# A change to a kernel

A Trainium2 kernel in Tile. Each change is traced through the code before it is run; then its result is given, and at the end why.

## The inputs

From the reference program:

~~~python
D_MODEL = 1024
BATCH = 1
SEQ = 128
DEPTH = 2
DEC_BATCH = 1
DEC_SEQ = 512
PAST_LEN = 128
GRID_W = 64
F_GROUPS = 4
F_GROUP_W = 128
F_W = F_GROUPS * F_GROUP_W
CONV_W = 512
CONV_K = 31
N_HEADS = 8
QK_NOPE = 64
QK_ROPE = 32
V_DIM = 64
QK_DIM = QK_NOPE + QK_ROPE
Q_LORA = 384
KV_LORA = 256
ROPE_BASE = 10000.0
Q_BLOCK = 128
N_BRANCH = 3
IN_COLS = F_W + 2 * CONV_W + Q_LORA + KV_LORA + QK_ROPE
D_FF = 2816
FFN_K = 3
EPS = 1e-6
kernel_name = 'hybrid_fourier_conformer_mla_prefix_dit'
~~~

The reference program's inputs, by name, type and shape:

~~~text
x_prompt: float32 [1, 128, 1024]
x_sample: float32 [1, 512, 1024]
cache_ckv: float32 [1, 2, 128, 256]
cache_krope: float32 [1, 2, 128, 32]
c: float32 [1, 1024]
c_ctx: float32 [1024]
ada_w: float32 [2, 1024, 6144]
ada_b: float32 [2, 6144]
norm1_g: float32 [2, 1024]
norm2_g: float32 [2, 1024]
w_in: float32 [2, 1024, 2208]
w_gate: float32 [2, 1024, 3072]
b_gate: float32 [2, 3072]
w_fourier: float32 [2, 512, 1024]
conv_dw: float32 [2, 31, 512]
conv_dw_b: float32 [2, 512]
conv_ln_g: float32 [2, 512]
conv_ln_b: float32 [2, 512]
w_conv_out: float32 [2, 512, 1024]
q_norm_g: float32 [2, 384]
w_q_up: float32 [2, 384, 768]
kv_norm_g: float32 [2, 256]
w_kv_up: float32 [2, 256, 1024]
qk_q_g: float32 [2, 96]
qk_k_g: float32 [2, 96]
w_mla_out: float32 [2, 512, 1024]
w_out: float32 [2, 1024, 1024]
ffn_up: float32 [2, 1024, 5632]
ffn_dw: float32 [2, 3, 5632]
ffn_dw_b: float32 [2, 5632]
ffn_down: float32 [2, 2816, 1024]
~~~

## The kernel

This version passes the check below. Parts that the changes do not touch are left out, as marked.

~~~python
# ... lines 1 to 5 stand in the diff
from concourse import mybir
from concourse.masks import make_identity
F32 = mybir.dt.float32
F32R = mybir.dt.float32r
AF = mybir.ActivationFunctionType
ALU = mybir.AluOpType
AX = mybir.AxisListType
DEPTH = 2
D = 1024
NT = 640
# ... lines 16 to 29 left out
PF_SIZES = [
    ("ada_b", 48), ("n1g", 8), ("n2g", 8), ("bg", 24), ("cdw", 124), ("cdb", 4), ("lng", 4), ("lnb", 4),
    ("qng", 3), ("kvng", 2), ("fdw", 132), ("fdb", 44), ("gq", 96), ("gk", 96),
]
PF = {}
_o = 0
for _n, _w in PF_SIZES:
    PF[_n] = (_o, _w)
    _o += _w
# ... lines 39 to 55 stand in the diff
        for m in range(3):
            kmajor("ql", l, m, 8, 128)
        for h in range(2):
            for k in range(2):
                plan.append((("kvu", l, h, k), 512, True))
# ... lines 61 to 68 stand in the diff
        for m in range(4):
            kmajor("f", l, m, 8, 128)
        for h in range(2):
            for kind in ("SC", "CS")[h]:
                plan.append(((kind, l, 0, h), 516, True))
# ... lines 74 to 94 stand in the diff
            j0 += n
    return plan
def load_groups(plan):
    groups = []
    cur, w = [], 0
    for i, (key, width, split) in enumerate(plan):
        if cur and (w + width > LOAD or plan[cur[0]][2] != split):
            groups.append((cur, w))
            cur, w = [], 0
        cur.append(i)
        w += width
    groups.append((cur, w))
    return groups
class Stream:
    def __init__(self, tc, pool, ws, look):
        self.tc, self.nc, self.pool, self.ws = tc, tc.nc, pool, ws
        self.plan = stream_plan()
        self.groups = load_groups(self.plan)
        self.where = {}
        off = 0
        for gi, (members, w) in enumerate(self.groups):
            c = 0
            for i in members:
                self.where[i] = (gi, c)
                c += self.plan[i][1]
        self.offs = []
        off = 0
        for members, w in self.groups:
            self.offs.append(off)
# ... lines 124 to 133 left out
            t = self.pool.tile([128, LOAD], F32, tag="raw", name=f"raw{self.next_load}", bufs=3)
# ... lines 135 to 140 left out
    def _ready_to(self, i):
        nc = self.nc
        while self.next_ready <= i and self.next_ready < len(self.plan):
# ... lines 144 to 146 left out
            key, w, split = self.plan[j]
            raw = self.loaded[gi]
            if split:
                hi = self.pool.tile([128, CH], F32R, tag="whi", name=f"whi{j}")
                lo = self.pool.tile([128, CH], F32R, tag="wlo", name=f"wlo{j}")
                nc.scalar.copy(hi[:, :w], raw[:, c : c + w])
# ... lines 153 to 159 left out
    def get(self, *key):
        assert self.plan[self.pos][0] == key, (self.plan[self.pos][0], key)
# ... lines 162 to 164 left out
        last = i
        while last + 1 < len(self.plan) and last < i + self.look and self.plan[last + 1][2]:
            last += 1
        self._ready_to(last)
        return self.ready.pop(i)
class Kern:
    def __init__(self, tc, ctx, A, O):
        self.tc, self.nc, self.ctx, self.A, self.O = tc, tc.nc, ctx, A, O
        nc = self.nc
        E = ctx.enter_context
        self.cst = E(tc.tile_pool(name="cst", bufs=1))
        self.lay = E(tc.tile_pool(name="lay", bufs=1))
# ... lines 177 to 183 stand in the diff
    def nm(self, s):
# ... lines 185 to 191 stand in the diff
        return self.tc.tile_pool(name=self.nm(name), bufs=bufs, side="left", reuse_waits="tile")
    def xt(self, w=NT, dt=F32, name="x"):
        return self.xp.tile([128, NT], dt, tag="x", name=self.nm(name))
    @staticmethod
    def v2(p, n=320):
        return p.rearrange("p (a b) -> p a b", a=2)[:, :, :n]
    @staticmethod
    def halves(t):
        return t.rearrange("p (a b) -> p a b", a=2)
    def setup(self):
# ... lines 202 to 205 left out
        for k in range(KT):
            t = self.xt()
            nc.sync.dma_start(out=t, in_=A["xT"][:, k, :])
            self.x.append(t)
        self.ident = c.tile([128, 128], F32, name="ident")
        make_identity(nc, self.ident)
# ... lines 212 to 215 left out
        self.pf = c.tile([128, DEPTH, NPF], F32, name="pf")
# ... lines 217 to 221 left out
        th = c.tile([128, 8, 2], F32, name="cth")
        nc.scalar.activation(th, cc, AF.Tanh, scale=0.5)
        nc.vector.scalar_tensor_tensor(th, th, 1.0, cc, op0=ALU.add, op1=ALU.mult)
        self.cpad = c.tile([128, 8, 32], F32, name="cpad")
        nc.gpsimd.memset(self.cpad, 0.0)
        nc.vector.tensor_scalar(self.cpad[:, :, 0:2], th, 0.5, None, op0=ALU.mult)
    def par(self, l, name):
# ... lines 229 to 239 stand in the diff
                nc.tensor.matmul(
# ... lines 241 to 249 stand in the diff
        dst = self.mods[l][:, g * 16 : (g + 1) * 16, :].rearrange("p (j b) v -> p j b v", j=4)
# ... lines 251 to 256 stand in the diff
        t = tmp("rt")
        pv = self.v2(p, w)
        yv, tv = self.halves(y), self.halves(t)
        nc.scalar.activation(yv, pv, AF.Ln, scale=1.0 / n, bias=self.eps[:, 0:1])
        nc.scalar.activation(yv, yv, AF.Exp, scale=-0.5)
        nc.vector.scalar_tensor_tensor(tv, yv, -0.5 / n, yv, op0=ALU.mult, op1=ALU.mult)
        nc.vector.scalar_tensor_tensor(tv, pv, n * EPS, tv, op0=ALU.add, op1=ALU.mult)
        nc.vector.scalar_tensor_tensor(yv, tv, 1.5, yv, op0=ALU.add, op1=ALU.mult)
        return y
    def rstd_small(self, pool, ss, n, shape, tag):
        nc = self.nc
        y = pool.tile(shape, F32, tag=tag + "y", name=self.nm(tag + "y"))
        t = pool.tile(shape, F32, tag=tag + "t", name=self.nm(tag + "t"))
        nc.scalar.activation(y, ss, AF.Ln, scale=1.0 / n, bias=self.eps[:, 0:1])
        nc.scalar.activation(y, y, AF.Exp, scale=-0.5)
        nc.vector.scalar_tensor_tensor(t, y, -0.5 / n, y, op0=ALU.mult, op1=ALU.mult)
        nc.vector.scalar_tensor_tensor(t, ss, n * EPS, t, op0=ALU.add, op1=ALU.mult)
        nc.vector.scalar_tensor_tensor(y, t, 1.5, y, op0=ALU.add, op1=ALU.mult)
# ... lines 275 to 281 left out
    def sumsq(self, tmp, tiles):
        nc = self.nc
        acc = tmp("sqa")
        for k, t in enumerate(tiles):
            if k == 0:
                nc.scalar.activation(acc, t, AF.Square)
            else:
                s = tmp("sq")
                nc.scalar.activation(s, t, AF.Square)
                nc.vector.tensor_tensor(acc, acc, s, op=ALU.add)
        return acc
    def norm(self, l, which, padded):
        nc = self.nc
        base = 0 if which == 1 else 24
        with self.rpool("nrm") as pool:
            def tmp(n):
                return pool.tile([128, NT], F32, tag="nt", name=self.nm(n), bufs=6)
            acc = self.sumsq(tmp, self.x)
            p = self.psum()
            self.colsum(p, acc)
            rs = self.rstd_big(tmp, p, D)
            Am = self.lay.tile([128, 8, 2], F32, tag=f"A{which}", name=self.nm("A"))
            md = self.mods[l]
            g = self.par(l, "n1g" if which == 1 else "n2g").unsqueeze(2).to_broadcast([128, 8, 2])
            nc.vector.scalar_tensor_tensor(Am, md[:, base + 8 : base + 16, :], 1.0, g, op0=ALU.add, op1=ALU.mult)
            hh, hl = [], []
            segs = ((0, 512, 0), (512, 128, 1))
            for k in range(KT):
                a = self.hp.tile([128, 644], F32R, tag="hh", name=self.nm("hh"))
                b = self.hp.tile([128, 644], F32R, tag="hl", name=self.nm("hl"))
                if padded:
                    for z in (a, b):
                        for c0, c1 in ((0, 1), (513, 514), (642, 644)):
                            nc.gpsimd.memset(z[:, c0:c1].bitcast(F32), 0.0)
                t = tmp("nt")
                for o, n, v in segs:
                    q = o + (0 if not padded else (1 if v == 0 else 2))
                    B = md[:, base + k, v : v + 1]
                    nc.vector.scalar_tensor_tensor(
                        t[:, o : o + n], self.x[k][:, o : o + n], Am[:, k, v : v + 1], rs[:, o : o + n],
                        op0=ALU.mult, op1=ALU.mult,
                    )
                    nc.scalar.activation(a[:, q : q + n], t[:, o : o + n], AF.Identity, bias=B)
                    nc.vector.scalar_tensor_tensor(
                        b[:, q : q + n], t[:, o : o + n], B, a[:, q : q + n].bitcast(F32),
                        op0=ALU.add, op1=ALU.subtract,
                    )
                hh.append(a)
                hl.append(b)
        return hh, hl
    def mm3(self, outs, wh, wl, xh, xl, start, stop):
        nc = self.nc
        for i, (w, x) in enumerate(((wh, xh), (wh, xl), (wl, xh))):
# ... lines 335 to 345 left out
                    outs, wh[:, k * M : (k + 1) * M], wl[:, k * M : (k + 1) * M], xh[kk], xl[kk],
                    start and kk == 0, stop and kk == n - 1,
                )
    def split(self, hi, lo, src):
        self.nc.scalar.copy(hi, src)
        self.nc.vector.tensor_tensor(lo, src, hi.bitcast(F32), op=ALU.subtract)
    def layer(self, l):
# ... lines 353 to 360 stand in the diff
                nc.sync.dma_start(out=xd[:, k, :], in_=self.x[k])
            xsrc = xd
# ... lines 363 to 372 stand in the diff
    def attention(self, l, h):
        nc, A, O = self.nc, self.A, self.O
        hh, hl = h
        def xtmp(n):
            return self.xt(name=n)
        gq = self.lay.tile([128, 96], F32, tag="gq", name=self.nm("gq"))
        pgq, pgk = self.par(l, "gq"), self.par(l, "gk")
        sc = 1.0 / math.sqrt(96.0)
        nc.vector.scalar_tensor_tensor(gq[:, 0:64], pgq[:, 0:64], sc, pgk[:, 0:64], op0=ALU.mult, op1=ALU.mult)
        nc.vector.tensor_scalar(gq[:, 64:96], pgq[:, 64:96], sc, None, op0=ALU.mult)
        with self.rpool("qkv") as qv:
# ... lines 384 to 390 stand in the diff
                ca = pp.tile([128, 2, 128], F32, name=self.nm("ca"))
                nc.sync.dma_start(out=ca, in_=A["cckv"][:, l])
                nc.sync.dma_start(out=krt[:, 4, :], in_=A["ckr"][:, l])
                for k in range(2):
                    self.split(ckh[k][:, 512:640], ckl[k][:, 512:640], ca[:, k, :])
                raw = []
                acc = self.xt(name="sqa")
                for m in range(2):
                    p = self.psum()
                    self.gemm(p, l, "kv", m, hh, hl)
                    r = self.xt(name="kvraw")
                    nc.scalar.copy(self.halves(r), self.v2(p))
                    if m == 0:
                        nc.scalar.activation(self.halves(acc), self.v2(p), AF.Square)
                    else:
                        s = self.xt(name="sq")
                        nc.scalar.activation(self.halves(s), self.v2(p), AF.Square)
                        nc.vector.tensor_tensor(acc, acc, s, op=ALU.add)
                    raw.append(r)
                p = self.psum()
# ... lines 411 to 413 left out
                for k in range(2):
                    r = raw[k]
                    nc.vector.scalar_tensor_tensor(r, r, g[:, k : k + 1], rs, op0=ALU.mult, op1=ALU.mult)
                    for o, q, n in ((0, 0, 512), (512, 640, 128)):
                        self.split(ckh[k][:, q : q + n], ckl[k][:, q : q + n], r[:, o : o + n])
                    nc.sync.dma_start(out=O["ckvT"][:, l, k, :], in_=r[:, 512:640])
                p = self.psum()
                self.gemm(p, l, "kr", 0, hh, hl, M=32)
                kr = pp.tile([32, NT], F32, name=self.nm("kr"))
                nc.scalar.copy(self.halves(kr), self.v2(p)[0:32])
                p = self.psum()
                for i in range(5):
                    nc.tensor.transpose(p[:, i * 32 : (i + 1) * 32], kr[:, i * 128 : (i + 1) * 128], self.ident[0:32, 0:32])
                nc.scalar.copy(krt[:, 0:4, :], p[:, 0:128].rearrange("p (i c) -> p i c", i=4))
                nc.scalar.copy(krt[:, 5, :], p[:, 128:160])
                nc.sync.dma_start(out=O["kr"][:, l], in_=krt[:, 5, :])
                ksq = pp.tile([128, 6, 32], F32, name=self.nm("ksq"))
                nc.scalar.activation(ksq, krt, AF.Square)
                kss = pp.tile([128, 6], F32, name=self.nm("kss"))
                nc.vector.tensor_reduce(kss, ksq, axis=AX.X, op=ALU.add)
# ... lines 434 to 465 left out
                for hf in range(2):
                    w = [self.st.get("kvu", l, hf, k) for k in range(2)]
                    for i in range(6):
                        p = self.psum()
                        ts_ = slice(i * 128, (i + 1) * 128)
# ... lines 471 to 477 left out
                        pv = p[:, 0:512].rearrange("p (h c) -> p h c", h=4)
# ... lines 479 to 494 left out
                    nc.vector.tensor_tensor(ssv, ssv, kss.unsqueeze(2).to_broadcast([128, 6, 4]), op=ALU.add)
                    rk = self.rstd_small(pp, ssv, 96, [128, 6, 4], "rk")
                    for i in range(6):
                        kd = kn[i][:, 4 * hf : 4 * hf + 4, :]
                        nc.vector.tensor_tensor(
                            kd[:, :, 0:64], kd[:, :, 0:64], rk[:, i, :].unsqueeze(2).to_broadcast([128, 4, 64]), op=ALU.mult
                        )
                        nc.vector.tensor_tensor(
                            kd[:, :, 64:96], kg[:, i, :].unsqueeze(1).to_broadcast([128, 4, 32]),
                            rk[:, i, :].unsqueeze(2).to_broadcast([128, 4, 32]), op=ALU.mult,
                        )
                for hf in range(2):
                    w = [self.st.get("qu", l, hf, k) for k in range(3)]
                    for i in range(5):
                        p = self.psum()
                        ts_ = slice(i * 128, (i + 1) * 128)
                        for k in range(3):
                            wh, wl = w[k][0][:, 0:384], w[k][1][:, 0:384]
                            ah, al = qlh[k][:, ts_], qll[k][:, ts_]
                            for j, (a, b) in enumerate(((ah, wh), (ah, wl), (al, wh))):
# ... lines 515 to 517 left out
                        pv = p[:, 0:384].rearrange("p (h c) -> p h c", h=4)
                        sq = pp.tile([128, 4, 96], F32, tag="qsq", name=self.nm("qsq"), bufs=1)
                        nc.scalar.activation(sq, pv, AF.Square)
                        ss = pp.tile([128, 4], F32, tag="qss", name=self.nm("qss"), bufs=2)
                        nc.vector.tensor_reduce(ss, sq, axis=AX.X, op=ALU.add)
                        rq = self.rstd_small(pp, ss, 96, [128, 4], "rq")
                        qd = qn[i][:, 4 * hf : 4 * hf + 4, :]
                        nc.vector.tensor_tensor(qd, pv, rq.unsqueeze(2).to_broadcast([128, 4, 96]), op=ALU.mult)
                        nc.vector.tensor_tensor(qd, qd, gq.unsqueeze(1).to_broadcast([128, 4, 96]), op=ALU.mult)
                        if i < 4:
                            qr = qd[:, :, 64:96]
                            t = pp.tile([128, 4, 32], F32, tag="qrt", name=self.nm("qrt"), bufs=2)
                            rp = self.rope[:, i, :].unsqueeze(1)
                            nc.vector.tensor_tensor(
                                t[:, :, 0:16], qr[:, :, 16:32], rp[:, :, 32:48].to_broadcast([128, 4, 16]), op=ALU.mult
                            )
                            nc.vector.tensor_tensor(
                                t[:, :, 16:32], qr[:, :, 0:16], rp[:, :, 48:64].to_broadcast([128, 4, 16]), op=ALU.mult
# ... lines 536 to 621 stand in the diff
        cb = self.par(l, "cdb")
        acc = []
        for m in range(4):
            a = mp.tile([128, UCW], F32, tag="cacc", name=self.nm("cacc"), bufs=4)
            for t in range(NTAP):
                ws = w[:, m * NTAP + t : m * NTAP + t + 1]
                if t == 0:
                    nc.vector.tensor_scalar(a, up[m][:, 0:UCW], ws, cb[:, m : m + 1], op0=ALU.mult, op1=ALU.add)
                else:
                    nc.vector.scalar_tensor_tensor(a, up[m][:, t : t + UCW], ws, a, op0=ALU.mult, op1=ALU.add)
                yield
            acc.append(a)
# ... lines 634 to 636 left out
        nc.vector.tensor_tensor(s, acc[0], acc[1], op=ALU.add)
        nc.vector.tensor_tensor(s, s, acc[2], op=ALU.add)
        nc.vector.tensor_tensor(s, s, acc[3], op=ALU.add)
        p = self.psum()
        self.colsum(p, s, UCW // 2)
        mu = tmp("cmu")
        nc.scalar.activation(self.halves(mu), self.v2(p, UCW // 2), AF.Copy, scale=1.0 / 512)
        yield
# ... lines 645 to 647 left out
        p = self.psum()
        self.colsum(p, sq, UCW // 2)
        rs = self.rstd_big(tmp, p, 512, UCW // 2)
        yield
        gh = self.lay.tile([128, 8], F32, tag="gh", name=self.nm("gh"))
        o0 = PF["lng"][0]
        nc.vector.tensor_scalar(gh, self.pf[:, l, o0 : o0 + 8], 0.5, None, op0=ALU.mult)
        for m in range(4):
            z = acc[m]
            nc.vector.scalar_tensor_tensor(z, z, gh[:, m : m + 1], rs, op0=ALU.mult, op1=ALU.mult)
            th = tmp("cth")
            nc.scalar.activation(th, z, AF.Tanh, bias=gh[:, 4 + m : 5 + m])
            nc.scalar.activation(z, z, AF.Identity, bias=gh[:, 4 + m : 5 + m])
            nc.vector.scalar_tensor_tensor(z, th, 1.0, z, op0=ALU.add, op1=ALU.mult)
            for o, q, n in ((0, 0, 512), (527, 512, 128)):
                self.split(U[0][m][:, q : q + n], U[1][m][:, q : q + n], z[:, o : o + n])
            yield
    def mixers(self, l, h, oT, xsrc):
        nc, tc = self.nc, self.tc
# ... lines 667 to 674 stand in the diff
            def b640(n):
                return [r640("b", F32R, 16) for _ in range(n)]
            U = (b640(4), b640(4))
            up = []
            cp = ctx.enter_context(self.rpool("cnv"))
            for m in range(4):
                u = cp.tile([128, UPW], F32, tag="up", name=self.nm("up"), bufs=5)
                for c0, c1 in ((0, 15), (527, 542), (670, 686)):
                    nc.gpsimd.memset(u[:, c0:c1], 0.0)
                p = self.psum()
                self.gemm(p, l, "g", m, hh, hl)
                th = r640("gt", F32, 2)
                nc.scalar.activation(self.halves(th), self.v2(p), AF.Sigmoid)
                p = self.psum()
                self.gemm(p, l, "a", m, hh, hl)
                for pc, tc_, n, uc in ((0, 0, 320, 15), (512, 320, 192, 335), (704, 512, 128, 542)):
                    nc.vector.tensor_tensor(u[:, uc : uc + n], th[:, tc_ : tc_ + n], p[:, pc : pc + n], op=ALU.mult)
                up.append(u)
            bg = self.conv_gen(l, cp, up, U)
            def fill(n):
                for _ in range(n):
                    next(bg, None)
            yh, yl = b640(4), b640(4)
# ... lines 698 to 707 stand in the diff
                x = []
                for k in range(KT):
                    t = self.xt()
                    nc.sync.dma_start(out=t, in_=xsrc[:, k, :])
                    x.append(t)
                self.x = x
# ... lines 714 to 720 stand in the diff
                with self.rpool("mm") as mm:
                    mh, ml = [], []
                    for m in range(8):
                        mh.append(mm.tile([128, NT], F32R, tag="mh", name=self.nm("mh"), bufs=8))
                        ml.append(mm.tile([128, NT], F32R, tag="ml", name=self.nm("ml"), bufs=8))
# ... lines 726 to 731 stand in the diff
                        self.addx(m, p, g1h, ((0, 0, 320, 0), (512, 320, 192, 0), (704, 512, 128, 1)))
    def addx(self, m, p, g, segs):
        for pc, xc, n, v in segs:
            xs = self.x[m][:, xc : xc + n]
            self.nc.vector.scalar_tensor_tensor(
                xs, p[:, pc : pc + n], g[:, m, v : v + 1], xs, op0=ALU.mult, op1=ALU.add
            )
    def gate(self, l, r640, gk, wk, m, hh, hl, yh, yl, bias, out):
        nc = self.nc
        p = self.psum()
        self.gemm(p, l, gk, m, hh, hl)
        th = r640("gt", F32, 2)
        nc.scalar.activation(self.halves(th), self.v2(p), AF.Tanh, scale=0.5, bias=bias)
        p = self.psum()
# ... lines 746 to 748 left out
        nc.vector.scalar_tensor_tensor(
            self.halves(out), self.halves(th), 1.0, self.v2(p), op0=ALU.add, op1=ALU.mult
        )
        return out
    def fourier(self, l, fo, hh, hl, yh, yl, r640, fill):
        nc = self.nc
        fT = []
        for m in range(4):
            p = self.psum()
            self.gemm(p, l, "f", m, hh, hl)
            t = fo.tile([128, NT], F32, tag="fT", name=self.nm("fT"), bufs=4)
            nc.scalar.copy(self.halves(t), self.v2(p))
            fT.append(t)
# ... lines 762 to 765 left out
        def pview(p):
            return self.v2(p, 260).rearrange("p r (g c) -> p r g c", g=2)
        R = self.tb[:, 0:130]
        for i in range(5):
            p = self.psum()
# ... lines 771 to 781 left out
            else:
                tp = fo.tile([128, 520], F32, tag="tp", name=self.nm("tp"))
                nc.scalar.copy(tview(tp), pview(p))
        def wcols(t, pr, kind):
            o, n = {"P": (0, 128), "Q": (128, 128), "K": (256, 2)}[kind]
            return t[:, pr * 260 + o : pr * 260 + o + n]
        ps = [self.psum() for _ in range(2)]
        for hf in range(2):
            for kind in ("SC", "CS")[hf]:
                wh, wl = self.st.get(kind, l, 0, hf)
                for pr in range(2):
                    for i2 in range(2):
                        i = 2 * hf + i2
                        r = slice(i2 * 258, (i2 + 1) * 258)
                        for j, (a, b) in enumerate(((Th, wh), (Th, wl), (Tl, wh))):
                            first = hf == 0 and i2 == 0 and j == 0
                            fin = hf == 1 and i2 == 1 and j == 2
                            if kind == "S":
                                nc.tensor.matmul(
                                    ps[pr][:, 512:770], lhsT=wcols(a[i], pr, "Q"), rhs=b[:, r], start=first, stop=fin
                                )
                            else:
                                nc.tensor.matmul(
                                    ps[pr][0:2, 512:770], lhsT=wcols(a[i], pr, "K"), rhs=b[:, r], start=False, stop=False
                                )
                                nc.tensor.matmul(
                                    ps[pr][:, 0:258], lhsT=wcols(a[i], pr, "P"), rhs=b[:, r], start=first, stop=fin
                                )
        for pr in range(2):
            pq = self.psum()
            Cp, Sp = self.tb[:, 130:196], self.tb[:, 196:262]
            nc.tensor.matmul(pq[:, 0:66], lhsT=wcols(tp, pr, "P"), rhs=Cp, start=True, stop=True)
            nc.tensor.matmul(pq[:, 512:578], lhsT=wcols(tp, pr, "Q"), rhs=Sp, start=True, stop=True)
            nc.tensor.matmul(pq[0:2, 512:578], lhsT=wcols(tp, pr, "K"), rhs=Cp, start=False, stop=True, skip_group_check=True)
            ym = self.xt(name="ym")
            yp = self.xt(name="yp")
            for src, o, L in ((ps[pr], 0, 512), (pq, 512, 128)):
                hw = L // 2 + 1
                pc = r640("gt", F32, 2)
                nc.scalar.copy(pc[:, 0:hw], src[:, 0:hw])
                nc.vector.tensor_tensor(ym[:, o : o + hw], pc[:, 0:hw], src[:, 512 : 512 + hw], op=ALU.subtract)
                nc.vector.tensor_tensor(yp[:, o : o + hw], pc[:, 0:hw], src[:, 512 : 512 + hw], op=ALU.add)
                for d, s in ((ym, yp), (yp, ym)):
                    nc.scalar.copy(d[:, o + hw : o + L], s[:, o + hw - 2 : o : -1])
                    nc.scalar.copy(d[0:2, o + hw : o + L], d[0:2, o + hw - 2 : o : -1])
# ... lines 827 to 837 stand in the diff
        with self.rpool("ffn") as fp:
            j0 = 0
            for part, n in enumerate(PARTS):
                act = []
                for j in range(j0, j0 + n):
                    tt = []
                    for s, kind in enumerate(("upa", "upb")):
                        jj = s * NFF + j
                        p = self.psum()
                        self.gemm(p, l, kind, j, hh, hl, outs=[(p[:, 0:322], 0, 322), (p[:, 512:834], 322, 644)])
                        raw = fp.tile([128, 644], F32, tag="fr", name=self.nm("fr"), bufs=2)
                        nc.scalar.copy(self.halves(raw), self.v2(p, 322))
                        t = fp.tile([128, 644], F32, tag="ft", name=self.nm("ft"), bufs=3)
                        nc.scalar.activation(
                            self.halves(t), self.v2(p, 322), AF.Identity,
                            scale=w[:, 3 * jj + 1 : 3 * jj + 2], bias=fb[:, jj : jj + 1],
                        )
                        for tap, o in ((0, 0), (2, 2)):
                            nc.vector.scalar_tensor_tensor(
                                t[:, 1:643], raw[:, o : o + 642], w[:, 3 * jj + tap : 3 * jj + tap + 1], t[:, 1:643],
                                op0=ALU.mult, op1=ALU.add,
                            )
                        tt.append(t)
                    th = fp.tile([128, 644], F32, tag="fh", name=self.nm("fh"), bufs=2)
                    c = slice(1, 643)
                    nc.scalar.activation(th[:, c], tt[0][:, c], AF.Tanh, scale=0.5)
                    nc.vector.scalar_tensor_tensor(th[:, c], th[:, c], 1.0, tt[0][:, c], op0=ALU.add, op1=ALU.mult)
                    nc.vector.tensor_tensor(th[:, c], th[:, c], tt[1][:, c], op=ALU.mult)
                    a = fp.tile([128, 644], F32R, tag="ah", name=self.nm("ah"), bufs=16)
# ... lines 867 to 872 stand in the diff
                    for q in range(2):
                        wh, wl = self.st.get("dn", l, m, part, q)
                        cnt = 4 if q == 0 else n - 4
                        for k in range(cnt):
                            kk = 4 * q + k
                            self.mm3(
# ... lines 879 to 883 left out
def build(tc, A, O):
    with ExitStack() as ctx:
        K = Kern(tc, ctx, A, O)
        K.setup()
        for l in range(DEPTH):
            K.layer(l)
def fourier_rows():
    rows = []
    for pr in range(2):
        for sign in range(2):
            for j in range(64):
                for g in range(2):
                    b = (2 * pr + g) * 128
                    rows.append(b + (j if sign == 0 else (64 if j == 0 else 128 - j)))
    return np.array(rows)
def tables():
# ... lines 900 to 914 left out
    tb = np.concatenate([R, Cp, Sp], axis=1).astype(np.float32)
# ... lines 916 to 927 left out
def pack(inp):
    f = np.float32
    I = {k: np.asarray(v) for k, v in inp.items()}
# ... lines 931 to 966 left out
    def chunk(key):
# ... lines 968 to 997 left out
        if k == "dn":
            part, q = key[3], key[4]
# ... lines 1000 to 1003 left out
    plan = stream_plan()
# ... lines 1005 to 1043 left out
~~~

## The check

Each version is built for the chip and then run in the instruction-level simulator with its race detector on. The run must end, and the outputs must be finite and agree with the reference within bounds. A version can fail by a data race, a semaphore race, a deadlock, NaN or inf, wrong values, a read of memory that it has not written, or a refusal by the build. The simulator fills memory that was never written with NaN and refuses most reads of bytes that still belong to an earlier tile. Tile gives a tile its slot at its first write; tiles of one tag take their slots in the order in which the code first writes them, while other ready work may be reordered; a deadlock over slots is found when the kernel is built.

## Change 1, to the kernel above

~~~diff
--- before.py
+++ after.py
@@ -1,5 +1,6 @@
 import math
-from contextlib import ExitStack
+from contextlib import ExitStack, contextmanager
+from itertools import chain
 import numpy as np
 import concourse.bass as bass
 import concourse.tile as tile
@@ -39,17 +40,17 @@
 NPF = _o
 def stream_plan():
     plan = []
-    def ada(l, g):
-        for k in range(8):
-            for h in range(4):
-                plan.append((("ada", l, g, k, h), 512, False))
+    def ada(l, g, k):
+        for h in range(4):
+            plan.append((("ada", l, g, k, h), 512, False))
     def kmajor(kind, l, m, n, width):
         half = n // 2 if n * width > CH else n
         for h in range(n // half if n % half == 0 else 1):
             plan.append(((kind, l, m, h), half * width, True))
     for l in range(DEPTH):
         if l == 0:
-            ada(l, 0)
+            for k in range(8):
+                ada(l, 0, k)
         for m in range(2):
             kmajor("kv", l, m, 8, 128)
         kmajor("kr", l, 0, 8, 32)
@@ -61,8 +62,6 @@
         for h in range(2):
             for k in range(3):
                 plan.append((("qu", l, h, k), 384, True))
-        ada(l, 1)
-        ada(l, 2)
         for m in range(4):
             kmajor("g", l, m, 8, 128)
             kmajor("a", l, m, 8, 128)
@@ -74,21 +73,23 @@
         for m in range(8):
             kmajor("gf", l, m, 8, 128)
             plan.append((("wf", l, m, 0), 512, True))
+            ada(l, 1, m)
         for m in range(8):
             kmajor("ga", l, m, 8, 128)
             plan.append((("wa", l, m, 0), 512, True))
+            ada(l, 2, m)
         for m in range(8):
             kmajor("gc", l, m, 8, 128)
             plan.append((("wc", l, m, 0), 512, True))
         for m in range(8):
             kmajor("wo", l, m, 8, 128)
-        if l + 1 < DEPTH:
-            ada(l + 1, 0)
         j0 = 0
         for p, n in enumerate(PARTS):
             for j in range(j0, j0 + n):
                 kmajor("upa", l, j, 8, 128)
                 kmajor("upb", l, j, 8, 128)
+                if l + 1 < DEPTH and j < 8:
+                    ada(l + 1, 0, j)
             for m in range(8):
                 plan.append((("dn", l, m, p, 0), 512, True))
                 plan.append((("dn", l, m, p, 1), (n - 4) * 128, True))
@@ -177,7 +178,7 @@
         self.stg = E(tc.tile_pool(name="stg", bufs=4))
         self.hp = E(tc.tile_pool(name="hp", bufs=8))
         self.xp = E(tc.tile_pool(name="xp", bufs=8))
-        self.ps = E(tc.tile_pool(name="ps", bufs=4, space=bass.MemoryType.PSUM))
+        self.ps = None
         self.dram = E(tc.tile_pool(name="dram", bufs=1, space=bass.MemoryType.DRAM))
         self.n = 0
         self.st = Stream(tc, self.stg, A["ws"], 2)
@@ -185,7 +186,16 @@
         self.n += 1
         return f"{s}_{self.n}"
     def psum(self):
-        return self.ps.tile([128, 1024], F32, tag="ps", name=self.nm("ps"))
+        return self.ps.tile([128, 1024], F32, tag="ps", name=self.nm("ps"), bufs=self.nbig)
+    def psum1(self):
+        return self.ps.tile([128, 512], F32, tag="ps1", name=self.nm("ps1"), bufs=8 - 2 * self.nbig)
+    @contextmanager
+    def psums(self, nbig):
+        old = (self.ps, getattr(self, "nbig", 0))
+        with self.tc.tile_pool(name=self.nm("psp"), bufs=1, space=bass.MemoryType.PSUM, reuse_waits="tile") as p:
+            self.ps, self.nbig = p, nbig
+            yield
+        self.ps, self.nbig = old
     def rpool(self, name, bufs=1):
         return self.tc.tile_pool(name=self.nm(name), bufs=bufs, side="right", reuse_waits="tile")
     def lpool(self, name, bufs=1):
@@ -229,11 +239,14 @@
         o, w = PF[name]
         return self.pf[:, l, o : o + w]
     def ada_group(self, l, g):
+        for _ in self.ada_gen(l, g):
+            pass
+    def ada_gen(self, l, g):
         nc = self.nc
         if g == 0:
             self.mods = getattr(self, "mods", {})
             self.mods[l] = self.cst.tile([128, 48, 2], F32, name=f"mod{l}")
-        p = self.psum()
+        p = self.psum1()
         for k in range(8):
             for j in range(4):
                 w = self.st.get("ada", l, g, k, j)
@@ -241,9 +254,10 @@
                     p[32 * j : 32 * j + 32, 0:512], lhsT=self.cpad[:, k, :], rhs=w,
                     start=(k == 0), stop=(k == 7),
                 )
+            yield
         sb = self.lay.tile([128, 512], F32, tag="adasb", name=self.nm("adasb"))
         nc.scalar.copy(sb, p[:, 0:512])
-        q = self.psum()
+        q = self.psum1()
         for b in range(4):
             nc.tensor.transpose(q[:, b * 128 : (b + 1) * 128], sb[:, b * 128 : (b + 1) * 128], self.ident)
         src = q[:, 0:512].rearrange("p (b j v) -> p j b v", b=4, j=4)[:, :, :, 0:2]
@@ -251,6 +265,7 @@
         ab = self.par(l, "ada_b")[:, g * 16 : (g + 1) * 16]
         abv = ab.rearrange("p (j b) -> p j b", j=4).unsqueeze(3).to_broadcast([128, 4, 4, 2])
         nc.vector.tensor_tensor(dst, src, abv, op=ALU.add)
+        yield
     def rstd_big(self, tmp, p, n, w=320):
         nc = self.nc
         y = tmp("rs")
@@ -353,8 +368,11 @@
         nc, tc, A, O = self.nc, self.tc, self.A, self.O
         last = l == DEPTH - 1
         if l == 0:
-            self.ada_group(0, 0)
-        h = self.norm(l, 1, False)
+            with self.psums(3):
+                self.ada_group(0, 0)
+                h = self.norm(l, 1, False)
+        else:
+            h = self.hnext
         if l > 0:
             xd = self.dram.tile([128, KT, NT], F32, name=f"xd{l}")
             for k in range(KT):
@@ -363,10 +381,14 @@
         else:
             xsrc = A["xT"]
         oT = self.attention(l, h)
-        self.ada_group(l, 1)
-        self.ada_group(l, 2)
-        m = self.mixers(l, h, oT, xsrc)
-        self.ffn(l)
+        with self.psums(3):
+            self.mixers(l, h, oT, xsrc)
+            h2 = self.norm(l, 2, True)
+        with self.psums(4):
+            self.ffn(l, h2)
+        if not last:
+            with self.psums(4):
+                self.hnext = self.norm(l + 1, 1, False)
         if last:
             for k in range(KT):
                 nc.sync.dma_start(out=O["yT"][:, k, :], in_=self.x[k])
@@ -384,7 +406,7 @@
             qn = [qv.tile([128, 8, 96], F32, name=self.nm("qn")) for i in range(5)]
             kn = [qv.tile([128, 8, 96], F32, name=self.nm("kn")) for i in range(6)]
             vv = [qv.tile([128, 4, 256], F32R, name=self.nm("vv")) for i in range(6)]
-            with self.rpool("prep") as pp:
+            with self.psums(4), self.rpool("prep") as pp:
                 ckh = [pp.tile([128, 768], F32R, name=self.nm("ckh")) for _ in range(2)]
                 ckl = [pp.tile([128, 768], F32R, name=self.nm("ckl")) for _ in range(2)]
                 krt = pp.tile([128, 6, 32], F32, name=self.nm("krt"))
@@ -536,86 +558,131 @@
                             )
                             nc.vector.tensor_tensor(qr, qr, rp[:, :, 0:32].to_broadcast([128, 4, 32]), op=ALU.mult)
                             nc.vector.tensor_tensor(qr, qr, t, op=ALU.add)
-            oT = [self.xt(name="oT") for _ in range(4)]
-            with self.rpool("att") as at:
-                for hd in range(8):
-                    self.head(at, hd, qn, kn, vv, oT)
+            oT = self.attend(qn, kn, vv)
         return oT
-    def head(self, at, hd, qn, kn, vv, oT):
-        nc = self.nc
-        odd = hd % 2
-        pq = self.psum()
-        for i in range(5):
-            nc.tensor.transpose(pq[0:96, i * 128 : (i + 1) * 128], qn[i][:, hd, :], self.ident)
-        qh = at.tile([96, NT], F32R, tag="qh", name=self.nm("qh"), bufs=2)
-        ql = at.tile([96, NT], F32R, tag="ql", name=self.nm("ql"), bufs=2)
-        self.split(qh, ql, pq[0:96, 0:640])
-        pk = self.psum()
-        for i in range(6):
-            nc.tensor.transpose(pk[0:96, i * 128 : (i + 1) * 128], kn[i][:, hd, :], self.ident)
-        kh = at.tile([96, 768], F32R, tag="kh", name=self.nm("kh"), bufs=2)
-        kl = at.tile([96, 768], F32R, tag="kl", name=self.nm("kl"), bufs=2)
-        self.split(kh, kl, pk[0:96, 0:768])
-        def softmax(src, shape):
-            mx = at.tile([128, 1], F32, tag="mx", name=self.nm("mx"), bufs=4)
-            nc.vector.tensor_reduce(mx, src, axis=AX.XY if len(shape) == 2 else AX.X, op=ALU.max, negate=True)
-            n = int(np.prod(shape))
-            P = self.xt(name="P")
-            sm = at.tile([128, 1], F32, tag="sm", name=self.nm("sm"), bufs=4)
-            dst = P[:, 0:n] if len(shape) == 1 else P.rearrange("p (a b) -> p a b", a=2)
-            nc.scalar.activation(dst, src, AF.Exp, bias=mx[:, 0:1], accum_out=sm[:, 0:1])
-            rc = at.tile([128, 1], F32, tag="rc", name=self.nm("rc"), bufs=4)
-            nc.vector.reciprocal(rc, sm)
-            nc.gpsimd.tensor_scalar(P[:, 0:n], P[:, 0:n], rc[:, 0:1], 1.0, op0=ALU.mult, op1=ALU.mult)
-            return P
-        def evac(po, n, o0):
-            t = at.tile([128, 256], F32, tag="ot", name=self.nm("ot"), bufs=1)
-            a, b = (slice(64, 128), slice(0, 64)) if odd else (slice(0, 64), slice(64, 128))
-            nc.scalar.copy(t[a, 0:n], po[b, 0:n])
-            return t[a], po[a], a
-        dst = oT[hd // 2]
-        for pr in range(2):
-            ph = at.tile([128, 5, 256], F32R, tag="ph", name=self.nm("ph"), bufs=2)
-            pl = at.tile([128, 5, 256], F32R, tag="pl", name=self.nm("pl"), bufs=2)
-            for u in range(2):
-                i = 2 * pr + u
-                p = self.psum()
-                ts_ = slice(i * 128, (i + 1) * 128)
-                for j, (a, b) in enumerate(((qh, kh), (qh, kl), (ql, kh))):
-                    for c in range(2):
+    def attend(self, qn, kn, vv):
+        nc = self.nc
+        oT = [self.xt(name="oT") for _ in range(4)]
+        with self.psums(2), self.rpool("att") as at:
+            def T(t):
+                return t.rearrange("p (a b) -> p a b", a=2)
+            qk, Ps, po = {}, {}, {}
+            def tp_q(hd):
+                qh = at.tile([96, NT], F32R, tag="qh", name=self.nm("qh"), bufs=2)
+                ql = at.tile([96, NT], F32R, tag="ql", name=self.nm("ql"), bufs=2)
+                p = self.psum1()
+                for i in range(4):
+                    nc.tensor.transpose(p[0:96, i * 128 : (i + 1) * 128], qn[i][:, hd, :], self.ident)
+                self.split(qh[:, 0:512], ql[:, 0:512], p[0:96, :])
+                qk[hd] = [qh, ql]
+            def tp_k(hd):
+                kh = at.tile([96, 768], F32R, tag="kh", name=self.nm("kh"), bufs=2)
+                kl = at.tile([96, 768], F32R, tag="kl", name=self.nm("kl"), bufs=2)
+                p = self.psum1()
+                for i in range(4):
+                    nc.tensor.transpose(p[0:96, i * 128 : (i + 1) * 128], kn[i][:, hd, :], self.ident)
+                self.split(kh[:, 0:512], kl[:, 0:512], p[0:96, :])
+                qk[hd] += [kh, kl]
+            def tp_r(hd):
+                qh, ql, kh, kl = qk[hd]
+                p = self.psum1()
+                for i, src in enumerate((kn[4], kn[5], qn[4])):
+                    nc.tensor.transpose(p[0:96, i * 128 : (i + 1) * 128], src[:, hd, :], self.ident)
+                self.split(kh[:, 512:768], kl[:, 512:768], p[0:96, 0:256])
+                self.split(qh[:, 512:640], ql[:, 512:640], p[0:96, 256:384])
+            def softmax(src, n):
+                mx = at.tile([128, 1], F32, tag="mx", name=self.nm("mx"), bufs=4)
+                nc.vector.tensor_reduce(mx, src, axis=AX.XY if n == NT else AX.X, op=ALU.max, negate=True)
+                P = at.tile([128, NT], F32, tag="P", name=self.nm("P"), bufs=4) if n == NT and self.alt else self.xt(name="P")
+                if n == NT:
+                    self.alt = not self.alt
+                sm = at.tile([128, 1], F32, tag="sm", name=self.nm("sm"), bufs=4)
+                dst = P[:, 0:n] if n < NT else self.halves(P)
+                nc.scalar.activation(dst, src, AF.Exp, bias=mx[:, 0:1], accum_out=sm[:, 0:1])
+                rc = at.tile([128, 1], F32, tag="rc", name=self.nm("rc"), bufs=4)
+                nc.vector.reciprocal(rc, sm)
+                nc.gpsimd.tensor_scalar(P[:, 0:n], P[:, 0:n], rc[:, 0:1], 1.0, op0=ALU.mult, op1=ALU.mult)
+                return P
+            def score(hd, i):
+                qh, ql, kh, kl = qk[hd]
+                if i < 4:
+                    p = self.psum()
+                    for j, (a, b) in enumerate(((qh, kh), (qh, kl), (ql, kh))):
+                        for c in range(2):
+                            nc.tensor.matmul(
+                                p[:, c * 512 : c * 512 + 320], lhsT=a[:, i * 128 : (i + 1) * 128],
+                                rhs=b[:, c * 320 : c * 320 + 320], start=(j == 0), stop=(j == 2),
+                            )
+                    Ps[hd, i] = softmax(self.v2(p), NT)
+                else:
+                    p = self.psum1()
+                    for j, (a, b) in enumerate(((qh, kh), (qh, kl), (ql, kh))):
                         nc.tensor.matmul(
-                            p[:, c * 512 : c * 512 + 320], lhsT=a[:, ts_], rhs=b[:, c * 320 : c * 320 + 320],
-                            start=(j == 0), stop=(j == 2),
+                            p[:, 0:256], lhsT=a[:, 512:640], rhs=b[:, 512:768], start=(j == 0), stop=(j == 2)
                         )
-                P = softmax(self.v2(p), (2, 320))
-                pt = self.psum()
-                for b in range(5):
-                    nc.tensor.transpose(pt[:, b * 128 : (b + 1) * 128], P[:, b * 128 : (b + 1) * 128], self.ident)
-                self.split(
-                    ph[:, :, u * 128 : (u + 1) * 128], pl[:, :, u * 128 : (u + 1) * 128],
-                    pt[:, 0:640].rearrange("p (b q) -> p b q", b=5),
-                )
-            po = self.psum()
-            for b in range(5):
+                    Ps[hd, i] = softmax(p[:, 128:256], 128)
+            pts = {}
+            def ptr(hd, b):
+                pt = self.psum1()
+                if b < 5:
+                    for i in range(4):
+                        nc.tensor.transpose(
+                            pt[:, i * 128 : (i + 1) * 128], Ps[hd, i][:, b * 128 : (b + 1) * 128], self.ident
+                        )
+                    ph = at.tile([128, 512], F32R, tag="ph", name=self.nm("ph"), bufs=2)
+                    pl = at.tile([128, 512], F32R, tag="pl", name=self.nm("pl"), bufs=2)
+                    self.split(ph, pl, pt)
+                    pts[hd, b] = (ph, pl)
+                else:
+                    nc.tensor.transpose(pt[:, 0:128], Ps[hd, 4][:, 0:128], self.ident)
+                    pp_ = at.tile([128, 256], F32R, tag="pp", name=self.nm("pp"), bufs=1)
+                    self.split(pp_[:, 0:128], pp_[:, 128:256], pt[:, 0:128])
+                    pts[hd, b] = pp_
+            def pv(hd, b):
+                odd = hd % 2
                 v = vv[b][:, hd // 2, odd * 128 : odd * 128 + 128]
-                nc.tensor.matmul(po[:, 0:256], lhsT=v, rhs=ph[:, b, :], start=(b == 0), stop=False)
-                nc.tensor.matmul(po[:, 0:256], lhsT=v, rhs=pl[:, b, :], start=False, stop=(b == 4))
-            t, o, a = evac(po, 256, pr * 256)
-            nc.vector.tensor_tensor(dst[a, pr * 256 : (pr + 1) * 256], o[:, 0:256], t, op=ALU.add)
-        p = self.psum()
-        for j, (a, b) in enumerate(((qh, kh), (qh, kl), (ql, kh))):
-            nc.tensor.matmul(p[:, 0:256], lhsT=a[:, 512:640], rhs=b[:, 512:768], start=(j == 0), stop=(j == 2))
-        P = softmax(p[:, 128:256], (128,))
-        pt = self.psum()
-        nc.tensor.transpose(pt[:, 0:128], P[:, 0:128], self.ident)
-        pp_ = at.tile([128, 256], F32R, tag="pp", name=self.nm("pp"), bufs=1)
-        self.split(pp_[:, 0:128], pp_[:, 128:256], pt[:, 0:128])
-        po = self.psum()
-        v = vv[5][:, hd // 2, odd * 128 : odd * 128 + 128]
-        nc.tensor.matmul(po[:, 0:256], lhsT=v, rhs=pp_, start=True, stop=True)
-        t, o, a = evac(po, 256, 512)
-        nc.vector.tensor_tensor(t, o[:, 0:256], t, op=ALU.add)
-        nc.vector.tensor_tensor(dst[a, 512:640], t[:, 0:128], t[:, 128:256], op=ALU.add)
+                if b < 5:
+                    if b == 0:
+                        po[hd] = self.psum1()
+                    for j, r in enumerate(pts[hd, b]):
+                        nc.tensor.matmul(po[hd], lhsT=v, rhs=r, start=(b == 0 and j == 0), stop=(b == 4 and j == 1))
+                else:
+                    po[hd, 5] = self.psum1()
+                    nc.tensor.matmul(po[hd, 5][:, 0:256], lhsT=v, rhs=pts[hd, b], start=True, stop=True)
+            def evac(hd, samp):
+                odd = hd % 2
+                a, c = (slice(64, 128), slice(0, 64)) if odd else (slice(0, 64), slice(64, 128))
+                dst = oT[hd // 2]
+                t = at.tile([128, 512], F32, tag="ot", name=self.nm("ot"), bufs=1)
+                if samp:
+                    p = po[hd]
+                    nc.scalar.copy(t[a], p[c])
+                    nc.vector.tensor_tensor(dst[a, 0:512], p[a], t[a], op=ALU.add)
+                else:
+                    p = po[hd, 5]
+                    nc.scalar.copy(t[a, 0:256], p[c, 0:256])
+                    nc.vector.tensor_tensor(t[a, 0:256], p[a, 0:256], t[a, 0:256], op=ALU.add)
+                    nc.vector.tensor_tensor(dst[a, 512:640], t[a, 0:128], t[a, 128:256], op=ALU.add)
+            self.alt = False
+            for hd in range(2):
+                tp_q(hd)
+                tp_k(hd)
+                tp_r(hd)
+            for i in range(5):
+                score(0, i)
+            for hd in range(8):
+                for i in range(6):
+                    if hd < 7 and i < 5:
+                        score(hd + 1, i)
+                    ptr(hd, i)
+                    if i > 0:
+                        pv(hd, i - 1)
+                    if hd < 6 and i in (1, 3, 5):
+                        (tp_q, tp_k, tp_r)[i // 2](hd + 2)
+                pv(hd, 5)
+                evac(hd, True)
+                evac(hd, False)
+        return oT
     def conv_gen(self, l, mp, up, U):
         nc = self.nc
         w = self.par(l, "cdw")
@@ -667,8 +734,6 @@
         hh, hl = h
         bgh = self.lay.tile([128, 24], F32, tag="bgh", name=self.nm("bgh"))
         nc.vector.tensor_scalar(bgh, self.par(l, "bg"), 0.5, None, op0=ALU.mult)
-        g1h = self.lay.tile([128, 8, 2], F32, tag="g1h", name=self.nm("g1h"))
-        nc.vector.tensor_scalar(g1h, self.mods[l][:, 16:24, :], 0.5, None, op0=ALU.mult)
         with self.rpool("mix") as mp, ExitStack() as ctx:
             def r640(tag, dt=F32, bufs=1):
                 return mp.tile([128, NT], dt, tag=tag, name=self.nm(tag), bufs=bufs)
@@ -698,10 +763,13 @@
             with self.lpool("fo") as fo:
                 self.fourier(l, fo, hh, hl, yh, yl, r640, fill)
             with self.lpool("m1") as lp:
+                ad = chain(self.ada_gen(l, 1), self.ada_gen(l, 2))
                 m1 = [lp.tile([128, NT], F32, tag="m1", name=self.nm("m1"), bufs=8) for _ in range(8)]
                 for m in range(8):
                     self.gate(l, r640, "gf", "wf", m, hh, hl, yh, yl, bgh[:, m : m + 1], m1[m])
+                    next(ad)
                     fill(13)
+                next(ad)
                 oh, ol = b640(4), b640(4)
                 for k in range(4):
                     self.split(oh[k], ol[k], oT[k])
@@ -714,7 +782,9 @@
                 for m in range(8):
                     t = self.gate(l, r640, "ga", "wa", m, hh, hl, oh, ol, bgh[:, 16 + m : 17 + m], None)
                     nc.vector.tensor_tensor(m1[m], m1[m], t, op=ALU.add)
+                    next(ad)
                     fill(2)
+                next(ad)
                 for _ in bg:
                     pass
                 ctx.close()
@@ -726,6 +796,8 @@
                         t = self.gate(l, r640, "gc", "wc", m, hh, hl, U[0], U[1], bgh[:, 8 + m : 9 + m], None)
                         nc.vector.tensor_tensor(m1[m], m1[m], t, op=ALU.add)
                         self.split(mh[m], ml[m], m1[m])
+                    g1h = self.lay.tile([128, 8, 2], F32, tag="g1h", name=self.nm("g1h"))
+                    nc.vector.tensor_scalar(g1h, self.mods[l][:, 16:24, :], 0.5, None, op0=ALU.mult)
                     for m in range(8):
                         p = self.psum()
                         self.gemm(p, l, "wo", m, mh, ml)
@@ -827,11 +899,10 @@
             self.split(yh[2 * pr], yl[2 * pr], ym)
             self.split(yh[2 * pr + 1], yl[2 * pr + 1], yp)
             fill(6)
-    def ffn(self, l):
-        nc = self.nc
-        hh, hl = self.norm(l, 2, True)
-        if l + 1 < DEPTH:
-            self.ada_group(l + 1, 0)
+    def ffn(self, l, h2):
+        nc = self.nc
+        hh, hl = h2
+        bg = self.ada_gen(l + 1, 0) if l + 1 < DEPTH else iter(())
         g2h = self.lay.tile([128, 8, 2], F32, tag="g2h", name=self.nm("g2h"))
         nc.vector.tensor_scalar(g2h, self.mods[l][:, 40:48, :], 0.5, None, op0=ALU.mult)
         w, fb = self.par(l, "fdw"), self.par(l, "fdb")
@@ -867,6 +938,10 @@
                     b = fp.tile([128, 644], F32R, tag="al", name=self.nm("al"), bufs=16)
                     self.split(a[:, c], b[:, c], th[:, c])
                     act.append((a, b))
+                    if part == 0:
+                        next(bg, None)
+                if part == 0:
+                    next(bg, None)
                 for m in range(8):
                     p = self.psum()
                     outs = [(p[:, 0:320], 1, 321), (p[:, 512:834], 321, 643)]
~~~

### Trace

1. Hunks, in order.
- Imports: `contextmanager` and `chain`.
- `stream_plan`: `ada` is cut per `k` and spread behind `wf`, `wa` and `upb`.
- `Kern.__init__`: the four-slot PSUM pool becomes `self.ps = None`.
- `psum`, `psum1`, `psums`: tag "ps" is 4 KiB with `nbig` slots; tag "ps1" is 2 KiB with `8 - 2 * nbig` slots.
- `ada_gen`: a generator that takes its tiles from `psum1`.
- `layer`: scopes `psums(3)`, `psums(3)`, `psums(4)`, `psums(4)`, and `hnext`.
- `attention`: prep runs under `psums(4)`, then `attend` under `psums(2)`.
- `attend`: replaces `head`; tags qh, ql, kh, kl, P, ph, pl, pp, ot, and xt slots.
- `mixers`: steps of `ad`; `g1h` moves later.
- `ffn`: receives `h2` and steps `bg`.

2. PSUM budget per scope. PSUM holds 8 banks of 2 KiB per partition. nbig=2 gives 2×4 + 4×2 = 16 KiB. nbig=3 gives 12 + 2×2 = 16 KiB. nbig=4 gives 16 KiB of "ps" and `bufs=8 - 8`, which is 0 slots of "ps1". Which callers reach `psum1` under each value is therefore what matters.

3. Layer 0 start: `psums(3)` encloses `ada_group(0, 0)`. `ada_gen` takes `p` (first ps1 slot) and `q` (second). Two slots cover it. `norm` takes one "ps". The generator is drained by `for _ in`, and its gets follow k=0..7, h=0..3, as the plan lists them.

4. Prep under `psums(4)`: the printed lines call only `self.psum()`. `gemm` receives `p`. The omitted lines cannot be checked, but `psum1` is a new name and unchanged lines do not use it. The pool closes before `attend` opens `psums(2)`, and `reuse_waits="tile"` orders the reuse.

5. `attend`, PSUM. Can the four ps1 slots jam? At hd=0, i=4: `po[0]` is held, `score(1,4)` takes one, `ptr(0,4)` one, and the rest are released by their splits or, for `score(0,4)`, by the exp in its softmax. At i=5, `ptr`, then `pv(hd,4)`, `tp_r(2)`, then `po[hd,5]`: `po[hd]` is the only long holder. The 512-wide fp32 outputs fill exactly one bank.

6. `attend`, xt slots. `self.alt` starts False, so i=0 and i=2 take xt, i=1 and i=3 take tag P, and i=4 takes xt: three xt per head. Tag P: two per head, two heads, 4 slots. xt at hd=5: oT[0..2] hold 3, head 5 holds 3, and `score(6,0)`, `score(6,2)` hold 2, together 8. `score(6,4)` wants a ninth. Does this lock? Its exp waits for `Ps[5,0]`, whose last reader is the transpose of `ptr(5,4)`. That transpose writes a ps1 tile other than the score's and reads, besides the constant `self.ident`, only head 5's P tiles, so it can run while the exp waits. The slot then frees. The suspicion fails at hd=5, and hd=6 has the same count before oT[3] is first written.

7. `attend`, qk tiles with bufs=2: heads 0 and 1 are filled first; `tp_q(2)` at hd=0, i=1 comes after `score(1,1)`. Head 0's scores are all done by then, so slot 0 is free. `tp_k(2)` at i=3 and `tp_r(2)` at i=5 touch head 2's tiles only. `score(2,0)` comes at hd=1, after all three.

8. Values in `attend`: `pv` takes `vv[b]` for b<5 with P columns b·128 of all four query blocks; `start` is at b=0, j=0 and `stop` at b=4, j=1. `evac` copies the opposite half to `t[a]` by ScalarE and adds `p[a]` and `t[a]`, one PSUM input. In the context part, `t[a, 0:128] + t[a, 128:256]` adds the hi and lo products. These match the old sums.

9. Mixers under `psums(3)`: `ad` steps 8 times in "gf", and the extra `next(ad)` runs copy, `q` and the final yield of group 1. The second loop does group 2 likewise, for 18 yields in all. The plan places `ada(l, 1, m)` after `wf` and `ada(l, 2, m)` after `wa`, as consumed. `p` and `q` use the 2 ps1 slots. In `fourier`, `ps[0]` and `ps[1]` hold two big slots and the third serves `pq`; `fill(6)` comes after `pq` has been read. `g1h` reads mods 16:24, written by group 1, steps 0..8, earlier in the code.

10. FFN. `with self.psums(4):` followed by `self.ffn(l, h2)`. In layer 0, `bg = self.ada_gen(l + 1, 0)`. A generator body runs at its first `next`, so `psum1()` is evaluated under the current scope, which is `nbig` = 4. At part 0, j=0, `next(bg, None)` executes `p = self.psum1()`, which calls `self.ps.tile([128, 512], F32, tag="ps1", ..., bufs=8 - 2 * self.nbig)` with bufs = 0.

11. Does anything close this? `ada_gen` has no branch to `psum()`, and nothing resets `nbig`; `psums` sets it before its `yield` and restores it on exit. `l + 1 < DEPTH` is 1 < 2, so `bg` is a real generator. The matmul `p[32 * j : 32 * j + 32, 0:512]` therefore needs a tile with zero slots. If 0 is taken literally, the pool has no slot or the call is refused; if 0 falls back to the pool's `bufs=1`, the pool needs 16 + 2 = 18 KiB once `self.psum()` with bufs=4 is counted, against 16 KiB. The Trainium skill page on PSUM gives 8 banks of 2 KiB. No reading leaves a legal build.

12. Remaining places. `hnext` runs under `psums(4)` with `norm` only, which takes "ps". The FFN plan order (upa, upb, ada for j<8) fits `next(bg)` if part 0 has 8 columns; PARTS is left out.

13. Weighing. Steps 3 to 9 close. Steps 10 and 11 find a certain fault on every schedule: a ps1 tile requested with zero slots beside a full PSUM. It should be met while the kernel is built, before any simulation. Whether it appears as a refused tile or lack of space (H), or as a wait for a slot that never exists (D), depends on the builder. A refusal is the likelier form, with deadlock second.

Verdict before the run: the build refuses it (chance of passing: 4 in 100).

### Result

The version deadlocked.

~~~text
DeadlockException: Deadlock detected!
Tile ps1_896_7126 (needed by I-7129, InstMatmult from kernel.py::253) is waiting for a slot of tag 'ps1' of pool 'psp_884'.
Tile raw131_7277 (needed by I-7278, InstDMACopy from kernel.py::137) is waiting for a slot of tag 'raw' of pool 'stg' (bufs=3); all of that tag's slots are held by raw126_7127, raw127_7131, raw130_7273.
If the tiles on a line above must be live at the same time, raise bufs= for their tag or give some of them another tag.
  line 1115, in kernel: with tile.TileContext(nc) as tc:
~~~

## Trying a fix

Steps 2, 10 and 11 found this: I-7129 at line 253 needs ps1_896_7126 from psp_884, the FFN pool in which `nbig` is 4 and tag "ps1" has no slot. The wait for raw131_7277 is likely a consequence. A repair can supply two ps1 slots within eight banks.

~~~diff
--- before.py
+++ after.py
@@ -385,5 +385,5 @@
             self.mixers(l, h, oT, xsrc)
             h2 = self.norm(l, 2, True)
-        with self.psums(4):
+        with self.psums(4 if last else 3):
             self.ffn(l, h2)
         if not last:
~~~

Layer 0 now gives its FFN three two-bank tiles and two one-bank tiles, 16 KiB in all. `p` and `q` of `ada_gen` fit, and each gemm needs one big tile at a time. The last layer steps no generator and keeps four. The other `psums(4)` scopes call only `psum()` in the printed lines. The risk is a second fault hidden so far, in the raw slots or in the simulated run of `attend`; the space and slot counts outweigh it. Chance of passing: 85 in 100.

The patched version passed the check.

The run confirms that three big tiles and two small ones serve layer 0's FFN, and that `attend`, the spread "ada" chunks and `hnext` pass the same check; the patched version was not run on a chip. The patch cures the fault. It gives up the fourth 4 KiB slot in layer 0's FFN. `psum1` would still get zero slots if a later edit called it under `psums(4)`; no printed line does now.

## Why change 1 failed

The deciding rule comes from the check's description: a tile gets its slot at its first write, and a deadlock over slots is found when the kernel is built. With zero slots for a tag, no release can end the wait. Before the change `ada_group` took both its tiles through `psum()` from one pool with `bufs=4`, in every part of the layer, so no scope could leave it without a slot.

On a chip. The build stops while the instructions are being ordered, so no program exists and nothing reaches a chip.

The trace in hindsight. Steps 10 and 11 found the right lines and the zero. Step 11's "No reading leaves a legal build" held. Step 13 went wrong in ranking a refusal above a deadlock, and the verdict followed it. Step 11 had left three readings open: no slot, a refused call, or a fallback to the pool's `bufs=1`. They were not weighed against the stated rule on first writes, which fits the first reading. The fallback would more likely have ended as a lack of space. The printed kernel does not show how the builder treats 0; the message does.

Step 5 calls `po[hd]` "the only long holder"; `po[hd, 5]` is also held until `evac`, which still fits four slots. The trace named no second fault, and the patched version passed without a change to `attend`.

To carry over. When a slot count is computed from a scope parameter, evaluate it in every scope where code that takes a tile of that tag runs. For a generator, that is where it is advanced, which may differ from where it is created. A tag left with zero slots then shows as a wait at the tile's first write, a build-time deadlock, rather than an error at the `tile()` call.
